# Two-layer transformer with latent attention, windowed attention, convolutional feed-forwards and norms

A Trainium2 kernel in raw Bass, and a series of changes to it. Each change is traced through the code, then its result is given.

SP streams weight chunks through four `raw` slots; ACT copies each chunk to `w_hi`, DVE subtracts to get `w_lo`, and PE multiplies both parts into alternating groups of PSUM banks. Most activations are split the same way through `cv` into high and low operands, counted by `operand_in_cv`, `operand_hi` and `operand_lo`. Pool adds up the squares for the norms and stages queries, keys and values for attention in two alternating slots. In attention PE runs scores two units ahead, while ACT and DVE handle the softmax and write `op_att`. Many buffers share bytes in the regions at `rg` and `ra`, and semaphore counts order every engine's use of them.

## The inputs

The reference program's inputs, by name, type and shape:

~~~text
x: float32 [1, 256, 2048]
positions: int32 [1, 256]
rel_bias: float32 [32, 32]
norm_mix: float32 [2, 2048]
norm_ffn: float32 [2, 2048]
mla_w_in: float32 [1, 2048, 1088]
mla_g_q: float32 [1, 512]
mla_g_kv: float32 [1, 512]
mla_w_qb: float32 [1, 512, 3072]
mla_w_kvb: float32 [1, 512, 4096]
mla_w_o: float32 [1, 2048, 2048]
swa_w_qkv: float32 [1, 2048, 2560]
swa_b_qkv: float32 [1, 2560]
swa_sinks: float32 [1, 32]
swa_w_o: float32 [1, 2048, 2048]
swa_b_o: float32 [1, 2048]
dil_w_qkv: float32 [1, 2048, 6144]
dil_w_o: float32 [1, 2048, 2048]
fox_w_in: float32 [1, 2048, 6160]
fox_b_f: float32 [1, 16]
fox_w_o: float32 [1, 2048, 2048]
ffn_w_in: float32 [2, 2048, 11264]
ffn_conv_w: float32 [2, 3, 11264]
ffn_conv_b: float32 [2, 11264]
ffn_w_out: float32 [2, 5632, 2048]
final_norm: float32 [2048]
~~~

## The kernel

This version passes the check below. Parts that the changes do not touch are left out, as marked.

~~~python
import math
from contextlib import ExitStack
import numpy as np
import concourse.bass as bass
from concourse import mybir
F32 = mybir.dt.float32
F32R = mybir.dt.float32r
I32 = mybir.dt.int32
ALU = mybir.AluOpType
ACT = mybir.ActivationFunctionType
P = 128
T = 256
D = 2048
KT = D // P
FF = 5632
FT = FF // P
RANK = 512
HEADS_A, NOPE, ROPE, VDIM = 16, 128, 64, 128
HEADS_B, KV_B, DH = 32, 4, 64
QKV_B = (HEADS_B + 2 * KV_B) * DH
EPS = 1e-6
NEG = -1e30
THETA = 10000.0
BUCKETS, MAX_DIST, WINDOW = 32, 2048, 128
SLOTS = 4
CH = 1024
EARLY = 2
AHEAD = 8
AHEAD_2 = 6
QCOLS = 2 * (NOPE + ROPE)
COLS = 512
PC_MIX, PC_FFN, PC_FIN, PC_GQ, PC_GKV, PC_BQKV, PC_BO = 0, 32, 64, 80, 84, 88, 108
PC_END0 = 124
PC_CONVW = 128
CT = 2 * FT
FFN_TURNS = FT // 4
PC_CONVB = PC_CONVW + 2 * 3 * CT
PC_END = PC_CONVB + 2 * CT
class Phase:
    def __init__(self, chunk0, chunks, group0, groups):
        self.c0, self.n, self.g0, self.ng = chunk0, chunks, group0, groups
        self.c1, self.g1 = chunk0 + chunks, group0 + groups
# ... lines 43 to 50 left out
PH, CHUNKS = phases()
OP0 = {"x": 0, "lat": 4, "a_out": 6, "f0_in": 10, "f0_out": 21, "b_out": 25, "f1_in": 29}
SQ0 = {"x": 0, "lat": 4, "a_out": 6, "f0_out": 10, "b_out": 14, "f1_out": 18}
NORM_SQ = [4, 5, 6, 10, 14, 18, 21]
UNITS_A, UNITS_B = HEADS_A // 2, HEADS_B // 2
def attention_banks(ph_out):
    scores = 4 * (ph_out.g0 % 2)
    return scores, 4 - scores, 6 - scores
OUT_BANKS = [(4 * (PH["f1_out"].g1 % 2) + 2 * k) % 8 for k in range(4)]
class Lin:
    def __init__(self, c, k=0, i=None):
        self.c, self.k, self.i = c, k, i
    def __add__(self, d):
        return Lin(self.c + d, self.k, self.i)
    def __sub__(self, d):
        return self + (-d)
    def times(self, m):
        return Lin(self.c * m, self.k * m, self.i)
    def over(self, d):
        assert self.i is None or self.k % d == 0
        return Lin(self.c // d, self.k // d, self.i)
    def mod(self, d):
        assert self.i is None or self.k % d == 0
        return self.c % d
    @property
    def v(self):
        return self.c if self.i is None else self.i * self.k + self.c
def sl(n, size):
    return slice(n.v, n.v + size) if n.i is None else bass.ds(n.v, size)
def repeat(eng, start, end, body):
    if end > start:
        with eng.Fori(start, end) as i:
            body(i)
class Steps:
    def __init__(self, eng, sem):
        self.eng, self.sem, self.n, self.at = eng, sem, 0, None
    def __call__(self, ins):
        ins.then_inc(self.sem, 1)
        self.n += 1
        return ins
    def sync(self):
        self.eng.wait_ge(self.sem, Lin(self.n, *(self.at or ())).v)
    def loop(self, start, end, per, body):
        n0 = self.n
        def inner(i):
            self.n, self.at = n0 - start * per, (per, i)
            body(i)
            assert self.n == n0 - start * per + per, f"steps in the loop: {self.n - n0 + start * per}"
# ... lines 99 to 101 left out
def build(nc, xt, positions, rel_bias, params, weights, swa_b_v, swa_sinks, c_ident, c_rot, c_invf, c_mask,
          c_onehot, out):
    bias_dram = nc.dram_tensor("bias_rows", [HEADS_B, P, 384], F32, kind="Internal").ap()
    top = [(nc.sbuf_base + 63) // 64 * 64]
    def region(nbytes):
        at = top[0]
        top[0] += (nbytes + 31) // 32 * 32
        assert top[0] <= nc.sbuf_usable_end, (top[0], nc.sbuf_usable_end)
        return at
    def place(name, shape, dt, at):
        return nc.alloc_sbuf_tensor_at(name, shape, dt, offset=at)
    def new(name, shape, dt=F32):
        return place(name, shape, dt, region(int(np.prod(shape[1:])) * 4))
# ... lines 115 to 143 left out
    st_q = place("st_q", [P, 2, 2, T], F32, ra + 9216)
    st_r = place("st_r", [P, 2, T], F32, ra + 13312)
    st_v = place("st_v", [P, 2, 2, T], F32, ra + 15360)
    mask = place("mask", [P, 384], F32, ra + 19456)
    k_rope = place("k_rope", [P, T], F32, ra + 20992)
    xr = place("xr", [P, 2, T], F32, ra + 22016)
    xc = place("xc", [P, 2, T], F32, ra + 24064)
    xk = place("xk", [P, T], F32, ra + 26112)
    brow = place("brow", [HEADS_B, 384], F32, ra + 27136)
    st_qb = place("st_qb", [P, 2, T], F32, ra + 9216)
    st_k = place("st_k", [P, 2, T], F32, ra + 11264)
    st_vb = place("st_vb", [P, 2, 2, DH], F32, ra + 15360)
    st_b = place("st_b", [P, 2, 2, T], F32, ra + 16384)
    k_both = place("k_both", [P, KV_B, T], F32, ra + 22016)
    rg = region(FT * 2 * T * 4)
    r_o = rg + 57344
    op_ffn = place("op_ffn", [P, FT, 2, T], F32R, rg)
    op_att = place("op_att", [P, KT, 2, T], F32R, r_o)
    op_lat = place("op_lat", [P, 8, 2, T], F32R, r_o)
    onehot = place("onehot", [BUCKETS + 1, 384], F32, rg + 20480)
    relb = place("relb", [BUCKETS + 1, HEADS_B], F32, rg + 22016)
    q_nope = place("q_nope", [P, HEADS_A, T], F32, rg)
    q_rope = place("q_rope", [P, UNITS_A, T], F32, rg + 16384)
    k_nope = place("k_nope", [P, HEADS_A, T], F32, rg + 24576)
    v_mla = place("v_mla", [P, 2, HEADS_A * VDIM], F32, rg + 40960)
    cos = place("cos", [P, T], F32, r_o + 16384)
    sin = place("sin", [P, T], F32, r_o + 17408)
    rot = place("rot", [P, P], F32, r_o + 18432)
    rsq = place("rsq", [P, T], F32, r_o + 18944)
    rsk = place("rsk", [P, T], F32, r_o + 19968)
    sqb = place("sqb", [P, T], F32, r_o + 20992)
    ang = place("ang", [P, T], F32, r_o + 22016)
    turn = place("turn", [P, T], F32, r_o + 23040)
    posi = place("posi", [P, T], I32, r_o + 24064)
    invf = place("invf", [P, 1], F32, r_o + 25088)
    q_win = place("q_win", [P, KT, T], F32, rg)
    win_bias = place("win_bias", [P, HEADS_B, T], F32, rg + 24576)
    v_win = cv[:, 2:4, :]
    bvrow = up[:, 0, 2:T + 2]
    ctx = ExitStack()
    with ctx:
        ps = ctx.enter_context(nc.psum_tensor("ps", [P, 8, 512], F32))
        def sem(name):
            return ctx.enter_context(nc.semaphore(name))
        x_in = [sem(f"x_in{q}") for q in range(4)]
        c_in = sem("c_in")
        par_in = sem("par_in")
        conv_in = sem("conv_in")
        rope_in = sem("rope_in")
        mask_in = sem("mask_in")
        bias_out = sem("bias_out")
        win_bias_in = sem("win_bias_in")
        sinks_in = sem("sinks_in")
        stored = sem("stored")
        const_set = sem("const_set")
        bias_row_product = sem("bias_row_product")
        brow_ready = sem("brow_ready")
        raw_full = [sem(f"raw_full{s}") for s in range(SLOTS)]
        hi_ready = sem("hi_ready")
        lo_ready = sem("lo_ready")
        chunk_used = sem("chunk_used")
        b_copied = sem("b_copied")
        banks_free = sem("banks_free")
        operand_in_cv = sem("operand_in_cv")
        operand_hi = sem("operand_hi")
        operand_lo = sem("operand_lo")
        squares_added = sem("squares_added")
        norm_sum = sem("norm_sum")
        norm_root_taken = sem("norm_root_taken")
        sqrt_done = sem("sqrt_done")
        dve_done = sem("dve_done")
        pool_done = sem("pool_done")
        lat_ready = sem("lat_ready")
        angle_ready = sem("angle_ready")
        trig_ready = sem("trig_ready")
        k_rope_ready = sem("k_rope_ready")
        rope_rotated = sem("rope_rotated")
        rope_read = sem("rope_read")
        q_ready = sem("q_ready")
        q_rope_ready = sem("q_rope_ready")
        v_ready = sem("v_ready")
        v_win_ready = sem("v_win_ready")
        k_ready = sem("k_ready")
        k_both_ready = sem("k_both_ready")
        nsink_ready = sem("nsink_ready")
        bias_staged = sem("bias_staged")
        q_placed = sem("q_placed")
        conv_ready = sem("conv_ready")
        silu_ready = sem("silu_ready")
        queries_staged = sem("queries_staged")
        values_staged = sem("values_staged")
        scores_done = sem("scores_done")
# ... lines 236 to 250 left out
        def _(sp):
            def x_tiles(q):
                sp.dma_start(h[:, 4 * q:4 * q + 4, :], xt[:, 4 * q * T:4 * (q + 1) * T]).then_inc(x_in[q], 16)
            def load(n, cols=CH):
                s = n.mod(SLOTS)
                if n.i is not None or n.c >= SLOTS:
                    sp.wait_ge(lo_ready, (n - (SLOTS - 1)).v)
                sp.dma_start(raw[s][:, 0:cols], weights[sl(n.times(P), P), 0:cols]).then_inc(raw_full[s], 16)
# ... lines 259 to 266 left out
            load(Lin(3))
            sp.dma_start(ident[:, :], c_ident).then_inc(c_in, 16)
            sp.dma_start(par[:, P:PC_END], params[:, P:PC_END]).then_inc(conv_in, 16)
            sp.dma_start(rot[:, :], c_rot).then_inc(rope_in, 16)
# ... lines 271 to 288 left out
        def _(pe):
            mm = nc.tensor.matmul
            def feature_tile(bank, whi, wlo, op, start, stop, cols=T):
                def high():
                    return mm(ps[:, bank, 0:2 * T], whi, op, start=start, stop=stop)
                def low():
                    return mm(ps[:, bank, 0:T], wlo, op[:, 0, :], start=False, stop=False)
# ... lines 296 to 320 left out
            def banks_of(g):
                if g.i is not None or g.c >= 2:
                    pe.wait_ge(banks_free, (g - 1).v)
                return 4 * g.mod(2)
            def sum_squares(norm, src, bank, cols=False):
                pe.wait_ge(squares_added, NORM_SQ[norm])
                z = mm(ps[:, bank, 0:T], ones[:, :], src[:, :], start=True, stop=True)
                if cols:
                    for half in range(2):
                        z = mm(ps[:, bank, T + half:T + half + 1], src[:, half * P:(half + 1) * P],
                               ones[:, 0:1], start=True, stop=True)
                z.then_inc(norm_sum, 1)
            ph = PH["a_in"]
            for g in range(2):
                for c in range(8):
                    if g == 0 and c % 2 == 0:
                        pe.wait_ge(operand_lo, OP0["x"] + c // 2 + 1)
                    if g == 1 and c == 0:
                        pe.wait_ge(norm_root_taken, 1)
                    w_chunk(Lin(ph.c0 + g * 8 + c), op_in, 2 * c, c == 0, c == 7,
                            banks_of(Lin(g)) if c == 0 else 4 * (g % 2)).then_inc(chunk_used, 1)
                    if g == 0 and c == 6:
                        sum_squares(0, sqa, 4)
                    if g == 1 and c == 3:
                        sum_squares(1, sqa, 2)
            banks_of(Lin(2))
            for c in range(2):
                n = Lin(ph.c0 + 16 + c)
                pe.wait_ge(lo_ready, (n + 1).v)
                for k in range(8):
                    w = slice(k * P, (k + 1) * P)
                    z = feature_tile(0, w_hi[n.mod(SLOTS)][:, w], w_lo[n.mod(SLOTS)][:, w],
                                     op_in[:, 8 * c + k, :, :], c == 0 and k == 0, c == 1 and k == 7)
                z.then_inc(chunk_used, 1)
            pe.wait_ge(brow_ready, 1)
            pe.wait_ge(banks_free, 2)
            pe.wait_ge(c_in, 16)
            mm(ps[0:HEADS_B, 6, 0:384], relb[:, :], onehot[:, :], start=True, stop=True).then_inc(bias_row_product, 1)
            ph = PH["a_q"]
            def rotate(r, bank, src):
                if r.i is not None or r.c >= 1:
                    pe.wait_ge(banks_free, (r + PH["a_q"].g0).v)
                    pe.wait_ge(rope_read, r.v)
                else:
                    pe.wait_ge(k_rope_ready, 1)
                mm(ps[:, bank, 0:T], rot[:, :], src, start=True, stop=True).then_inc(rope_rotated, 1)
            def q_group(k):
                b0 = 3 * (k + 1).mod(2)
                pe.wait_ge(banks_free, (k + (ph.g0 - 1)).v)
                for c in range(2):
                    n = k.times(2) + (ph.c0 + c)
                    s = n.mod(SLOTS)
                    pe.wait_ge(lo_ready, (n + 1).v)
                    for m in range(3):
                        for kt in range(2):
                            w = slice(kt * QCOLS + m * P, kt * QCOLS + (m + 1) * P)
                            z = feature_tile(b0 + m, w_hi[s][:, w], w_lo[s][:, w], op_lat[:, 2 * c + kt, :, :],
                                             c == 0 and kt == 0, c == 1 and kt == 1)
                    z.then_inc(chunk_used, 1)
            pe.wait_ge(operand_lo, OP0["lat"] + 1)
            q_group(Lin(0))
            pe.wait_ge(rope_in, 5 * 16)
# ... lines 383 to 387 left out
            def q_turn(i):
                for gi in range(2):
                    q_group(Lin(gi, 2, i))
                    rotate(Lin(gi, 2, i), 6, xr[:, (gi + 1) % 2, :])
# ... lines 392 to 396 left out
            ph = PH["a_kv"]
            pe.wait_ge(operand_lo, OP0["lat"] + 2)
            pe.wait_ge(rope_read, 7)
            pe.wait_ge(norm_root_taken, 3)
            def value_columns(w, k):
                return w[:, k * COLS:(k + 1) * COLS].rearrange("p (h c) -> p h c", h=2)[:, :, P:2 * P]
            def kv_turn(i, first=False):
                for gi in range(2):
                    g = Lin(ph.g0 + gi, 2, i)
# ... lines 406 to 417 left out
            def attention(u0, units, scores, values, banks, inputs, early):
                def score(u):
                    pe.wait_ge(queries_staged, (u + u0 + 1).v)
                    if u.i is not None or u.c >= 2:
                        pe.wait_ge(maxima_done, (u + u0 - 1).v)
                    scores(u, banks[0] + 2 * u.mod(2)).then_inc(scores_done, 1)
# ... lines 424 to 432 left out
                def value(u):
                    pe.wait_ge(probs_t_copied, (u + u0 + 1).v)
                    pe.wait_ge(values_staged, (u + u0 + 1).v)
                    if u.i is not None or u.c >= 2:
                        pe.wait_ge(outputs_lo, (u + u0 - 1).v)
                    values(u, banks[2] + u.mod(2)).then_inc(outputs_done, 1)
                def step(u, ahead=True):
                    if ahead:
                        score(u + 2)
                    turn_p(u)
                    value(u - 1)
                pe.wait_ge(banks_free, inputs.g1 - 1)
                score(Lin(0))
                score(Lin(1))
                score(Lin(2))
                pe.wait_ge(banks_free, inputs.g1)
                turn_p(Lin(0))
                step(Lin(1))
                repeat(pe, 1, units // 2 - 1, lambda i: [step(Lin(k, 2, i)) for k in range(2)])
                step(Lin(units - 2), ahead=False)
                pe.wait_ge(maxima_done, units + u0)
                early(0)
                step(Lin(units - 1), ahead=False)
                early(1)
                value(Lin(units - 1))
            def scores_a(u, bank):
                p = u.mod(2)
                for hh in range(2):
                    r = slice(64 * hh, 64 * hh + 64)
                    for q0, keys, o in ((0, P, 0), (P, T, P)):
                        o = ps[:, bank + hh, o:o + keys]
                        mm(o, st_q[:, p, hh, q0:q0 + P], k_nope[:, sl(u.times(2) + hh, 1), 0:keys],
                           start=True, stop=False)
                        z = mm(o, st_r[r, p, q0:q0 + P], k_rope[r, 0:keys], start=False, stop=True)
                return z
            def values_a(u, bank):
                p = u.mod(2)
                for hh in range(2):
                    v = slice(hh * VDIM, (hh + 1) * VDIM)
                    mm(ps[:, bank, hh * T:(hh + 1) * T], st_v[:, p, 0, v], probs_t[p][:, hh, 0:T],
                       start=True, stop=False)
                    z = mm(ps[:, bank, hh * T + P:(hh + 1) * T], st_v[:, p, 1, v], probs_t[p][:, hh, T:384],
                           start=False, stop=True)
                return z
            def early_chunk(ph, per_unit, u0):
                def chunk(c):
                    pe.wait_ge(outputs_lo, u0 + per_unit * (c + 1))
                    w_chunk(Lin(ph.c0 + c), op_att, 2 * c, c == 0, False, 4 * (ph.g0 % 2)).then_inc(chunk_used, 1)
                return chunk
            def groups(ph, op, kts, first_wait, norm=None, rs_cols=False, start=0, end=None):
                per = kts // 2
                turns = (ph.n // (2 * per)) if end is None else end
                def body(i, first=False):
                    for gi in range(2):
                        g = Lin(ph.g0 + gi, 2, i)
                        if first and gi == 1 and norm is not None:
                            pe.wait_ge(norm_root_taken, norm + 1)
                        b0 = banks_of(g)
                        for c in range(start if first and gi == 0 else 0, per):
# ... lines 492 to 500 left out
            def plain_groups(g, n, op, per):
                for gi in range(2):
                    b0 = banks_of(g + gi)
                    for c in range(per):
                        w_chunk(n + (gi * per + c), op, 2 * c, c == 0, c == per - 1, b0).then_inc(chunk_used, 1)
            def att_wait(done):
                return lambda c: pe.wait_ge(outputs_lo, done) if c == EARLY else None
            def op_wait(base):
                return lambda c: pe.wait_ge(operand_lo, base + c // 2 + 1) if c % 2 == 0 else None
            attention(0, UNITS_A, scores_a, values_a, attention_banks(PH["a_out"]), PH["a_kv"],
                      early_chunk(PH["a_out"], 1, 0))
            groups(PH["a_out"], op_att, KT, att_wait(UNITS_A), start=EARLY)
            groups(PH["f0_in"], op_in, KT, op_wait(OP0["a_out"]), norm=3)
            groups(PH["f0_out"], op_ffn, FT, op_wait(OP0["f0_in"]))
            ph = PH["b_in"]
            b0 = banks_of(Lin(ph.g0))
            for c in range(8):
                n = Lin(ph.c0 + c)
                op_wait(OP0["f0_out"])(c)
                w_chunk(n, op_in, 2 * c, c == 0, c == 7, b0, tiles=(0, 1))
                token_chunk(n, op_in, 2 * c, c == 0, c == 7, b0 + 2,
                            lambda w, k: w[:, k * COLS + T:(k + 1) * COLS]).then_inc(chunk_used, 1)
                if c == 4:
                    pe.wait_ge(banks_free, ph.g0)
                    sum_squares(4, sqa, 4 - b0, True)
            pe.wait_ge(norm_root_taken, 5)
            repeat(pe, 0, 2, lambda i: plain_groups(Lin(ph.g0 + 1, 2, i), Lin(ph.c0 + 8, 16, i), op_in, 8))
            def scores_b(u, bank):
# ... lines 529 to 547 left out
            groups(PH["b_out"], op_att, KT, att_wait(UNITS_A + UNITS_B), start=EARLY)
            groups(PH["f1_in"], op_in, KT, op_wait(OP0["b_out"]), norm=5)
            groups(PH["f1_out"], op_ffn, FT, op_wait(OP0["f1_in"]))
            def transposes(q, src, bank):
                pe.wait_ge(y_scaled, q + 1)
                for half in range(2):
                    if q == 3 and half == 1:
                        pe.wait_ge(norm_root_taken, 7)
                    for j in range(4):
                        z = nc.tensor.transpose(ps[:, bank + half, j * P:(j + 1) * P],
# ... lines 558 to 567 left out
            for half in range(2):
# ... lines 569 to 571 left out
                for j in range(4):
                    z = mm(o, cg[:, j, tokens], ones[:, 0:1], start=False, stop=j == 3)
            z.then_inc(norm_sum, 1)
            transposes(3, lambda j: cv[:, j, :], yb[3])
        @block.scalar
        def _(act):
            f = nc.scalar.activation
            def split(n, cols=CH):
                if n.i is None and n.c >= CHUNKS:
                    return
                s = n.mod(SLOTS)
                act.wait_ge(raw_full[s], (n.over(SLOTS).times(16) + 16).v)
                if n.i is not None or n.c >= SLOTS:
                    act.wait_ge(chunk_used, (n - (SLOTS - 1)).v)
                f(w_hi[s][:, 0:cols], raw[s][:, 0:cols], ACT.Copy).then_inc(hi_ready, 1)
            def b_half(g, last_chunk, tiles=4, bias=None):
                act.wait_ge(chunk_used, (last_chunk + 1).v)
                if g.i is not None or g.c >= 1:
                    act.wait_ge(banks_free, g.v)
                b0 = 4 * g.mod(2)
                if bias is None:
                    f(half_b[:, 0:tiles, :], ps[:, b0:b0 + tiles, T:2 * T], ACT.Copy).then_inc(b_copied, 1)
                    return
                for j in range(tiles):
                    z = f(half_b[:, j, :], ps[:, b0 + j, T:2 * T], ACT.Identity, bias=bias(j))
                z.then_inc(b_copied, 1)
            def op_high(k, dst):
                act.wait_ge(operand_in_cv, (k - 3).v)
                f(dst, cv[:, :, :], ACT.Copy).then_inc(operand_hi, 1)
            def norm_root(norm, dst, bank, width, scale=1.0, cols=None):
                act.wait_ge(norm_sum, norm + 1)
                act.wait_ge(const_set, 1)
                z = f(dst, ps[:, bank, 0:T], ACT.Sqrt, bias=eps[:, 1:2] if scale != 1.0 else eps[:, 0:1],
                      scale=1.0 / width / scale ** 2)
                if cols is not None:
                    z = f(rs_col[:, cols:cols + 2], ps[:, bank, T:T + 2], ACT.Sqrt, bias=eps[:, 0:1], scale=1.0 / width)
                z.then_inc(norm_root_taken, 1)
            act.wait_ge(par_in, 16)
            for q in range(4):
                act.wait_ge(x_in[q], 16)
                for m in range(4 * q, 4 * q + 4):
                    z = f(op_in[:, m, 0, :], h[:, m, :], ACT.Copy, scale=par[:, PC_MIX + m:PC_MIX + m + 1])
                z.then_inc(operand_hi, 1)
# ... lines 615 to 618 left out
            for c in range(AHEAD, ph.n + AHEAD_2):
                split(Lin(c), CH if c < ph.n else 2 * QCOLS)
                if c == 10:
                    norm_root(0, inv_rms[:, :], 4, D)
                if c == AHEAD + 1:
                    act.wait_ge(angle_ready, 1)
# ... lines 625 to 653 left out
            ph = PH["a_kv"]
            def kv_group(k, splits=True):
                g = k + ph.g0
                b0 = 4 * g.mod(2)
# ... lines 658 to 666 left out
            def attention(u0, units, banks, sinks, out_high, place_q=None):
# ... lines 668 to 680 left out
                def pt_copy(u):
                    act.wait_ge(probs_transposed, (u + u0 + 1).v)
                    if u.i is not None or u.c >= 2:
                        act.wait_ge(outputs_done, (u + u0 - 1).v)
                    f(probs_t[u.mod(2)][:, :, :], ps[:, banks[1]:banks[1] + 2, 0:384],
                      ACT.Copy).then_inc(probs_t_copied, 1)
                def o_high(u):
                    act.wait_ge(outputs_done, (u + u0 + 1).v)
                    out_high(u).then_inc(outputs_hi, 1)
                def step(u, ahead=True):
                    if u.i is not None or u.c >= 2:
                        o_high(u - 2)
# ... lines 693 to 754 left out
            def b_body(i):
                for j in range(16):
                    split(Lin(ph.c0 + AHEAD + SLOTS + j, 16, i))
                    if j in (7, 15):
                        b_half(Lin(ph.g0 + (j + 1) // 8, 2, i), Lin(ph.c0 + 8 + j, 16, i))
            repeat(act, 0, 2, b_body)
            banks = attention_banks(PH["b_out"])
            def place_q(u):
                if u.i is not None or u.c >= 2:
                    act.wait_ge(scores_done, (u + UNITS_A - 1).v)
                if u.i is None and u.c == 0:
                    act.wait_ge(banks_free, ph.g1 - 1)
                f(st_qb[:, u.mod(2), :], q_win[:, sl(u, 1), :], ACT.Copy).then_inc(q_placed, 1)
            def both_halves(dst, kv):
                for d in range(2):
                    z = f(dst[64 * d:64 * d + 64, :], cv[64 * (kv % 2):64 * (kv % 2) + 64, kv // 2, :], ACT.Copy)
                z.then_inc(k_both_ready, 1)
# ... lines 772 to 788 left out
            f(rs_col[:, 4:6], ps[:, OUT_BANKS[3] + 1, 0:2], ACT.Sqrt, bias=eps[:, 0:1],
              scale=1.0 / D).then_inc(norm_root_taken, 1)
            act.wait_ge(sqrt_done, 1)
            for half in range(2):
# ... lines 793 to 797 left out
        def _(dve):
            v = nc.vector
            done = Steps(dve, dve_done)
            def split(n, cols=CH):
                if n.i is None and n.c >= CHUNKS:
                    return
                s = n.mod(SLOTS)
                dve.wait_ge(hi_ready, (n + 1).v)
                v.tensor_tensor(w_lo[s][:, 0:cols], raw[s][:, 0:cols], w_hi[s][:, 0:cols].bitcast(F32),
                                ALU.subtract).then_inc(lo_ready, 1)
            def spread(a, tiles):
                return bass.AP(a.tensor, a.offset, [list(a.ap[0]), [0, tiles], [1, T]])
            def col(n):
                return par[:, sl(n, 1)]
            def gains(k, src, gain, tiles=4):
                if k.i is not None or k.c >= 1:
                    dve.wait_ge(operand_lo, k.v)
                for j in range(tiles):
                    z = v.tensor_scalar(cv[:, j, :], src(j), col(gain + j), None, ALU.mult)
                z.then_inc(operand_in_cv, 1)
            def op_low(k, dst, hi):
                dve.wait_ge(operand_hi, (k + 1).v)
                v.tensor_tensor(dst, cv[:, :, :], hi.bitcast(F32), ALU.subtract).then_inc(operand_lo, 1)
            def operand(k, op, tile0):
                op_low(k, op[:, sl(tile0, 4), 1, :], op[:, sl(tile0, 4), 0, :])
# ... lines 823 to 831 left out
            for c in range(SLOTS, AHEAD):
                split(Lin(c))
            def inverse(norm, dst):
                dve.wait_ge(norm_root_taken, norm + 1)
                for d in dst:
                    done(v.reciprocal(d, d))
                done.sync()
            def angles():
                dve.wait_ge(rope_in, 5 * 16)
                done(v.tensor_copy(turn[:, :], posi[:, :]))
                done.sync()
                done(v.tensor_scalar(ang[:, :], turn[:, :], invf[:, 0:1], None, ALU.mult))
                done.sync()
                magic = 1.5 * 2.0 ** 23
                done(v.tensor_scalar(turn[:, :], ang[:, :], 1.0 / (2 * math.pi), magic, ALU.mult, ALU.add))
                done.sync()
                done(v.tensor_scalar(turn[:, :], turn[:, :], magic, None, ALU.subtract))
                done.sync()
                c1 = 6.28125
                c2 = float(np.float32(np.round((2 * math.pi - c1) * 2 ** 20) / 2 ** 20))
                c3 = 2 * math.pi - c1 - c2
                for c in (c1, c2, c3):
                    done(v.scalar_tensor_tensor(ang[:, :], turn[:, :], -c, ang[:, :], ALU.mult, ALU.add))
                    done.sync()
                lim = 3.1415925
                done(v.tensor_scalar(sin[:, :], ang[:, :], lim, -lim, ALU.min, ALU.max))
                done(v.tensor_scalar(cos[:, :], ang[:, :], math.pi / 2, None, ALU.add))
                done.sync()
                done(v.tensor_scalar(turn[:, :], cos[:, :], math.pi, -2 * math.pi, ALU.is_gt, ALU.mult))
                done.sync()
                done(v.tensor_tensor(cos[:, :], cos[:, :], turn[:, :], ALU.add))
                done.sync()
                v.tensor_scalar(cos[:, :], cos[:, :], lim, -lim, ALU.min, ALU.max).then_inc(angle_ready, 1)
            def sum_banks(g, tiles, dst, src=None):
                dve.wait_ge(b_copied, (g + 1).v)
                b0 = 4 * g.mod(2)
                return v.tensor_tensor(dst, ps[:, b0:b0 + tiles, 0:T], half_b[:, 0:tiles, :], ALU.add)
            def over_rms(g, tiles, dst, r):
                sum_banks(g, tiles, dst).then_inc(banks_free, 1)
                dve.wait_ge(banks_free, (g + 1).v)
                return v.tensor_tensor(dst, dst, spread(r[:, :], tiles), ALU.mult)
            def scaled(g, tiles, dst, r):
                done(over_rms(g, tiles, dst, r))
                done.sync()
            def latent(g, r, gain):
                dve.wait_ge(operand_lo, OP0["lat"] + g)
                for j in range(4):
                    z = v.scalar_tensor_tensor(cv[:, j, :], cg[:, j, :], col(Lin(gain + j)), r[:, :], ALU.mult, ALU.mult)
                z.then_inc(operand_in_cv, 1)
            ph = PH["a_in"]
            for c in range(AHEAD, ph.n + AHEAD_2):
                split(Lin(c), CH if c < ph.n else 2 * QCOLS)
                if c == AHEAD:
                    angles()
                if c == 10:
                    inverse(0, [inv_rms[:, :]])
                if c == 11:
                    over_rms(Lin(0), 4, cg[:, :, :], inv_rms).then_inc(lat_ready, 1)
                    dve.wait_ge(lat_ready, 1)
                if c == 15:
                    inverse(1, [rsq[:, :]])
                    latent(0, rsq, PC_GQ)
                    operand(Lin(OP0["lat"]), op_lat, Lin(0))
                if c == 19:
                    dve.wait_ge(operand_in_cv, OP0["lat"] - 3)
                    over_rms(Lin(1), 4, cg[:, :, :], inv_rms).then_inc(lat_ready, 1)
                    dve.wait_ge(lat_ready, 2)
                if c == 21:
                    sum_banks(Lin(2), 1, xk[:, :]).then_inc(banks_free, 1)
                    dve.wait_ge(banks_free, 3)
                    v.tensor_tensor(xk[:, :], xk[:, :], inv_rms[:, :], ALU.mult).then_inc(k_rope_ready, 1)
            dve.wait_ge(k_rope_ready, 1)
            dve.wait_ge(trig_ready, 1)
            ph = PH["a_q"]
            def rope_finish(r, bank, x, dst):
                done(v.tensor_tensor(xc[:, 0, :], x, cos[:, :], ALU.mult))
                dve.wait_ge(rope_rotated, (r + 1).v)
                v.tensor_tensor(xc[:, 1, :], ps[:, bank, 0:T], sin[:, :], ALU.mult).then_inc(rope_read, 1)
                done.sync()
                dve.wait_ge(rope_read, (r + 1).v)
                v.tensor_tensor(dst, xc[:, 0, :], xc[:, 1, :], ALU.add).then_inc(q_rope_ready, 1)
                dve.wait_ge(q_rope_ready, (r + 1).v)
            def q_group(k, cols, last=False):
                dve.wait_ge(b_copied, (k + (ph.g0 + 1)).v)
                b0 = 3 * (k + 1).mod(2)
# ... lines 917 to 939 left out
            ph = PH["a_kv"]
            def kv_group(k, splits=True):
                g = k + ph.g0
                sum_banks(g, 2, k_nope[:, sl(k.times(2), 2), :]).then_inc(banks_free, 1)
                if splits:
                    for c in range(2):
                        split(k.times(2) + (ph.c0 + AHEAD_2 + c))
# ... lines 947 to 949 left out
            def attention(u0, units, banks, loop_steps, masked, sinks, out_low):
# ... lines 951 to 990 left out
                def low(u):
                    dve.wait_ge(outputs_hi, (u + u0 + 1).v)
                    out_low(u).then_inc(outputs_lo, 1)
                def step(u, ahead=True):
                    if ahead:
                        maxes(u + 1)
                    normal(u)
                    if u.i is not None or u.c >= 2:
                        low(u - 2)
# ... lines 1000 to 1015 left out
            def add_residual(g, tile0):
# ... lines 1017 to 1022 left out
                dve.wait_ge(banks_free, (g + 1).v)
            def residual(ph, kts, k0, gain, static=False):
                per = kts // 2
                turns = ph.n // (2 * per)
# ... lines 1027 to 1063 left out
            def ffn_in(ph, layer, k0):
                def body(i):
                    for j in range(16):
# ... lines 1067 to 1078 left out
                        if j == 13:
                            dve.wait_ge(silu_ready, Lin(FFN_TURNS * layer + 1, 1, i).v)
                            v.tensor_tensor(cv[:, :, :], cv[:, :, :], cg[:, :, :], ALU.mult).then_inc(operand_in_cv, 1)
                        if j == 15:
                            operand(Lin(k0, 1, i), op_ffn, Lin(0, 4, i))
# ... lines 1084 to 1087 left out
            inverse(3, [inv_rms[:, :]])
            dve.wait_ge(operand_lo, OP0["a_out"] + 4)
            dve.wait_ge(const_set, 2)
            dve.wait_ge(conv_in, 16)
# ... lines 1092 to 1094 left out
            ph = PH["b_in"]
            dve.wait_ge(operand_lo, OP0["f0_out"] + 4)
            for j in range(SLOTS):
                split(Lin(ph.c0 + AHEAD + j))
# ... lines 1099 to 1126 left out
            for c in range(SLOTS, AHEAD):
                split(Lin(PH["b_out"].c0 + c))
            residual(PH["b_out"], KT, OP0["b_out"], PC_FFN + KT)
            inverse(5, [inv_rms[:, :]])
            dve.wait_ge(operand_lo, OP0["b_out"] + 4)
            ffn_in(PH["f1_in"], 1, OP0["f1_in"])
            residual(PH["f1_out"], FT, None, None, static=True)
            for m in range(4):
                z = v.tensor_scalar(cv[:, m, :], h[:, KT - 4 + m, :], col(Lin(PC_FIN + KT - 4 + m)), None, ALU.mult)
            z.then_inc(y_scaled, 1)
            dve.wait_ge(norm_root_taken, 7)
            v.reciprocal(rs_col[:, 4:6], rs_col[:, 4:6]).then_inc(sqrt_done, 1)
            dve.wait_ge(sqrt_done, 1)
            for half in range(2):
                for q in (1, 3):
                    dve.wait_ge(y_transposed, 2 * q + half + 1)
                    v.tensor_scalar(yt[:, half, q * 512:(q + 1) * 512], ps[:, OUT_BANKS[q] + half, :],
                                    rs_col[:, 4 + half:5 + half], None, ALU.mult).then_inc(y_dve, 1)
        @block.gpsimd
        def _(pool):
            g_ = nc.gpsimd
            done = Steps(pool, pool_done)
            g_.memset(ones[:, :], 1.0)
            g_.memset(eps[:, 0:1], EPS)
            g_.memset(sqa[:, :], 0.0)
            g_.memset(eps[:, 1:2], EPS * (NOPE + ROPE)).then_inc(const_set, 1)
            def squares(src, tmp, acc, k):
                done(g_.tensor_tensor(tmp, src, src, ALU.mult))
                done.sync()
                for j in range(4):
                    z = g_.tensor_tensor(acc[:, :], acc[:, :], tmp[:, j, :], ALU.add)
                    if j < 3:
                        done(z)
                        done.sync()
                z.then_inc(squares_added, 1)
            pool.wait_ge(const_set, 1)
            for q in range(4):
                pool.wait_ge(x_in[q], 16)
                squares(h[:, 4 * q:4 * q + 4, :], up[:, :, 0:T], sqa, q)
                pool.wait_ge(squares_added, q + 1)
            pool.wait_ge(norm_sum, 1)
            done(g_.memset(sqa[:, :], 0.0))
            done(g_.memset(sqb[:, :], 0.0))
            done.sync()
            pool.wait_ge(rope_in, 5 * 16)
            g_.memset(relb[BUCKETS:BUCKETS + 1, :], 1.0).then_inc(brow_ready, 1)
            pool.wait_ge(brow_ready, 1)
            for g in range(2):
                pool.wait_ge(lat_ready, g + 1)
                squares(cg[:, :, :], up[:, :, 0:T], (sqa, sqb)[g], 4 + g)
                pool.wait_ge(squares_added, 5 + g)
            pool.wait_ge(norm_sum, 3)
            pool.wait_ge(chunk_used, PH["a_in"].c1)
            done(g_.memset(sqa[:, :], 0.0))
            pool.dma_start(mask[:, :], c_mask).then_inc(mask_in, 16)
            pool.wait_ge(q_ready, UNITS_A)
            pool.wait_ge(q_rope_ready, 1 + UNITS_A)
            def stage(u, u0, copies, read, staged, place):
                if u.i is not None or u.c >= 2:
                    pool.wait_ge(read, (u + u0 - 1).v)
                    g_.tensor_tensor(fence[:, place:place + 1], ones[:, 0:1], ones[:, 0:1], ALU.mult)
                copies(u, u.mod(2)).then_inc(staged, 1)
            def q_a(u):
                def copies(u, p):
                    g_.tensor_copy(st_q[:, p, :, :], q_nope[:, sl(u.times(2), 2), :])
                    return g_.tensor_copy(st_r[:, p, :], q_rope[:, sl(u, 1), :])
                stage(u, 0, copies, scores_done, queries_staged, 2 + u.mod(2))
            def v_a(u):
                def copies(u, p):
                    return g_.tensor_copy(st_v[:, p, :, :], v_mla[:, :, sl(u.times(T), T)])
                stage(u, 0, copies, outputs_done, values_staged, 4 + u.mod(2))
            def step_a(u):
                q_a(u + 2)
                v_a(u)
            q_a(Lin(0))
            q_a(Lin(1))
            pool.wait_ge(brow_ready, 2)
            pool.wait_ge(v_ready, PH["a_kv"].ng - 1)
            pool.dma_start(bias_dram, bass.AP(brow[:, :].tensor, brow[:, :].offset,
                                              [list(brow[:, :].ap[0]), [0, P], [1, 384]])).then_inc(bias_out, 16)
            pool.wait_ge(v_ready, PH["a_kv"].ng)
            v_a(Lin(0))
            q_a(Lin(2))
            step_a(Lin(1))
            repeat(pool, 1, UNITS_A // 2 - 1, lambda i: [step_a(Lin(k, 2, i)) for k in range(2)])
            v_a(Lin(UNITS_A - 2))
            v_a(Lin(UNITS_A - 1))
            def residual_squares(ph, sq0):
                def body(i):
                    for gi in range(2):
                        pool.wait_ge(banks_free, Lin(ph.g0 + gi + 1, 2, i).v)
                        squares(h[:, sl(Lin(4 * gi, 8, i), 4), :], cg[:, :, :], sqa, None)
                        pool.wait_ge(squares_added, Lin(sq0 + gi + 1, 2, i).v)
                done.loop(0, 2, 8, body)
            residual_squares(PH["a_out"], SQ0["a_out"])
            pool.wait_ge(norm_sum, 4)
            done(g_.memset(sqa[:, :], 0.0))
            g_.memset(up[:, :, 0:2], 0.0).then_inc(const_set, 1)
            done.sync()
            residual_squares(PH["f0_out"], SQ0["f0_out"])
            pool.wait_ge(norm_sum, 5)
# ... lines 1228 to 1240 left out
            def q_b(u, kv):
                def keys(u, p):
                    if kv is None:
                        return g_.tensor_tensor(fence[:, 10 + p:11 + p], ones[:, 0:1], ones[:, 0:1], ALU.mult)
                    pool.wait_ge(k_both_ready, KV_B + 1)
                    return g_.tensor_copy(st_k[:, p, :], k_both[:, sl(kv, 1), :])
                def biases(u, p):
                    return g_.tensor_copy(st_b[:, p, :, :], win_bias[:, sl(u.times(2), 2), :])
                stage(u, UNITS_A, keys, scores_done, queries_staged, 2 + u.mod(2))
                stage(u, UNITS_A, biases, maxima_done, bias_staged, 6 + u.mod(2))
            def v_b(u, kv):
                def copies(u, p):
                    if kv is None:
                        return g_.tensor_tensor(fence[:, 8 + p:9 + p], ones[:, 0:1], ones[:, 0:1], ALU.mult)
                    return g_.tensor_copy(st_vb[:, p, :, :], v_win[:, :, sl(kv.times(DH), DH)])
                stage(u, UNITS_A, copies, outputs_done, values_staged, 4 + u.mod(2))
            def turn_b(i, t=0, last=False):
                for k in range(4):
                    if not (last and k >= 2):
                        q_b(Lin(k + 2 + 4 * t, 4, i), Lin(t + 1, 1, i) if k >= 2 else None)
                    v_b(Lin(k + 4 * t, 4, i), Lin(t, 1, i) if k < 2 else None)
# ... lines 1262 to 1274 left out
def tables():
# ... lines 1276 to 1285 left out
    invf = np.tile(invf, P // half).reshape(P, 1)
# ... lines 1287 to 1298 left out
def kernel(**inputs):
# ... lines 1300 to 1345 left out
    for name, a in arrays.items():
        args.append(nc.dram_tensor(name, a.shape, mybir.dt.from_np(a.dtype), kind="ExternalInput").ap())
    y = nc.dram_tensor("y", (T, D), F32, kind="ExternalOutput").ap()
# ... lines 1349 to 1352 left out
~~~

## The check

Each version is built for the chip and then run in the instruction-level simulator with its race detector on. The run must end, and the outputs must be finite and agree with the reference within bounds. A version can fail by a data race (a PSUM bank conflict among them), a semaphore race, a deadlock, NaN or inf, wrong values, a read of memory that it has not written, or a refusal by the build. The simulator fills memory that was never written with NaN and refuses most reads of bytes that still belong to an earlier tile.

## Change 1, to the kernel above

~~~diff
--- before.py
+++ after.py
@@ -166,6 +166,7 @@
     q_rope = place("q_rope", [P, UNITS_A, T], F32, rg + 16384)
     k_nope = place("k_nope", [P, HEADS_A, T], F32, rg + 24576)
     v_mla = place("v_mla", [P, 2, HEADS_A * VDIM], F32, rg + 40960)
+    k_pad = place("k_pad", [P, 2, T], F32, r_o + 25600)
     cos = place("cos", [P, T], F32, r_o + 16384)
     sin = place("sin", [P, T], F32, r_o + 17408)
     rot = place("rot", [P, P], F32, r_o + 18432)
@@ -217,6 +218,7 @@
         angle_ready = sem("angle_ready")
         trig_ready = sem("trig_ready")
         k_rope_ready = sem("k_rope_ready")
+        k_pad_ready = sem("k_pad_ready")
         rope_rotated = sem("rope_rotated")
         rope_read = sem("rope_read")
         q_ready = sem("q_ready")
@@ -457,13 +459,14 @@
                 value(Lin(units - 1))
             def scores_a(u, bank):
                 p = u.mod(2)
+                if u.i is None and u.c == 0:
+                    pe.wait_ge(k_pad_ready, 1)
                 for hh in range(2):
-                    r = slice(64 * hh, 64 * hh + 64)
                     for q0, keys, o in ((0, P, 0), (P, T, P)):
                         o = ps[:, bank + hh, o:o + keys]
                         mm(o, st_q[:, p, hh, q0:q0 + P], k_nope[:, sl(u.times(2) + hh, 1), 0:keys],
                            start=True, stop=False)
-                        z = mm(o, st_r[r, p, q0:q0 + P], k_rope[r, 0:keys], start=False, stop=True)
+                        z = mm(o, st_r[:, p, q0:q0 + P], k_pad[:, hh, 0:keys], start=False, stop=True)
                 return z
             def values_a(u, bank):
                 p = u.mod(2)
@@ -1198,6 +1201,11 @@
             def step_a(u):
                 q_a(u + 2)
                 v_a(u)
+            done(g_.memset(k_pad[:, :, :], 0.0))
+            done.sync()
+            for hh in range(2):
+                z = g_.tensor_copy(k_pad[64 * hh:64 * hh + 64, hh, :], k_rope[64 * hh:64 * hh + 64, :])
+            z.then_inc(k_pad_ready, 1)
             q_a(Lin(0))
             q_a(Lin(1))
             pool.wait_ge(brow_ready, 2)
~~~

The change has Pool build k_pad, a zero-padded copy of k_rope's two halves, and has scores_a contract all partitions of st_r against it after waiting on k_pad_ready. Two things are to be checked: whether the memset and both copies into k_pad have landed once k_pad_ready reaches 1, and whether every scores_a read of k_pad precedes the op_att writes to the same bytes.

The memset counts on `pool_done` and `done.sync()` waits for it, so both copies start on zeroed bytes. `z` is the second copy. A Pool instruction completes when all eight Q7 cores have signalled, and each core works in order, so `k_pad_ready` at 1 covers the first copy too.

`k_pad` spans `r_o + 25600` to 27648. At 2048 bytes a tile these bytes lie in `op_att` tiles 12 and 13, unit 6. `o_high(6)` waits for `outputs_done` at 7, raised by `value(6)`, which PE issues after `score(7)`; matmuls complete in order. Both places hold for PE.

Pool itself goes straight on to `q_a(Lin(0))`, where `stage` skips its wait because `u.c` is 0. The Trainium skill's GPSIMD Engine Reference says a core starts the next instruction once its own share is done. The second copy starts at partition 64, so core 0 reads `k_rope` partitions 64-79. The 128-partition copy into `st_q` gives those partitions to core 4, which is idle in the 64-partition copy. Two cores read the same sixteen partitions with no wait between them, which is a race.

Verdict: it fails with a data race.

Result: the version failed with a data race.

~~~text
RaceCondition: Serialization hazard (Pool instruction with Q7 core 0 reading SBUF partitions 64-79 then Pool instruction with Q7 core 4 reading SBUF partitions 64-79): the earlier instruction is Pool instruction #47 and engine Pool is only synchronized with Pool instructions through #45 when the current instruction issues; two Q7 cores both reading, or both writing, the same 16 SBUF partitions at the same time can corrupt data and hang the Pool engine (seen on trn2 hardware). Make the Pool engine wait for the earlier instruction's completion before it issues the current one.
Earlier instruction:
I-11999 :  PL TensorCopy out=[dt.float32@k_pad_110_set+33024:[[512, 64], [1, 256]]] in=[dt.float32@k_rope_91_set+16384:[[256, 64], [1, 256]]]  update:S[k_pad_ready]++1
Current instruction:
[cut]
~~~

## Change 2, to the kernel above

~~~diff
--- before.py
+++ after.py
@@ -166,6 +166,7 @@
     q_rope = place("q_rope", [P, UNITS_A, T], F32, rg + 16384)
     k_nope = place("k_nope", [P, HEADS_A, T], F32, rg + 24576)
     v_mla = place("v_mla", [P, 2, HEADS_A * VDIM], F32, rg + 40960)
+    k_pad = place("k_pad", [P, 2, T], F32, r_o + 25600)
     cos = place("cos", [P, T], F32, r_o + 16384)
     sin = place("sin", [P, T], F32, r_o + 17408)
     rot = place("rot", [P, P], F32, r_o + 18432)
@@ -217,6 +218,7 @@
         angle_ready = sem("angle_ready")
         trig_ready = sem("trig_ready")
         k_rope_ready = sem("k_rope_ready")
+        k_pad_ready = sem("k_pad_ready")
         rope_rotated = sem("rope_rotated")
         rope_read = sem("rope_read")
         q_ready = sem("q_ready")
@@ -457,13 +459,14 @@
                 value(Lin(units - 1))
             def scores_a(u, bank):
                 p = u.mod(2)
+                if u.i is None and u.c == 0:
+                    pe.wait_ge(k_pad_ready, 1)
                 for hh in range(2):
-                    r = slice(64 * hh, 64 * hh + 64)
                     for q0, keys, o in ((0, P, 0), (P, T, P)):
                         o = ps[:, bank + hh, o:o + keys]
                         mm(o, st_q[:, p, hh, q0:q0 + P], k_nope[:, sl(u.times(2) + hh, 1), 0:keys],
                            start=True, stop=False)
-                        z = mm(o, st_r[r, p, q0:q0 + P], k_rope[r, 0:keys], start=False, stop=True)
+                        z = mm(o, st_r[:, p, q0:q0 + P], k_pad[:, hh, 0:keys], start=False, stop=True)
                 return z
             def values_a(u, bank):
                 p = u.mod(2)
@@ -1198,6 +1201,12 @@
             def step_a(u):
                 q_a(u + 2)
                 v_a(u)
+            done(g_.memset(k_pad[:, :, :], 0.0))
+            done.sync()
+            for hh in range(2):
+                z = g_.tensor_copy(k_pad[64 * hh:64 * hh + 64, hh, :], k_rope[64 * hh:64 * hh + 64, :])
+            z.then_inc(k_pad_ready, 1)
+            pool.wait_ge(k_pad_ready, 1)
             q_a(Lin(0))
             q_a(Lin(1))
             pool.wait_ge(brow_ready, 2)
~~~

The change fills a zero-padded k_pad from k_rope on Pool, which then waits on k_pad_ready itself, and scores_a multiplies full-height st_r by k_pad. Two things are to be checked: whether the bytes of k_pad stay free of op_att writes until the last scores_a read, and whether the k_pad_ready waits on Pool and PE order the whole fill before its first use.

`k_pad` takes 2048 bytes from `r_o + 25600`, which are `op_att[:, 12, 1, :]` and `op_att[:, 13, 0, :]`. `early_chunk` reads tiles from `2 * c` once unit c is done, so tiles 12 and 13 belong to unit 6. `o_high(6)` waits for `outputs_done` at 7, and `low(6)` waits for `outputs_hi` at 7. PE raises the seventh `outputs_done` in `step(Lin(units - 1), ahead=False)`, while `score(7)` is issued in step 5. By the Trainium skill's page TensorE: Matmul & The Clock Gate, matmuls complete in program order, so every read of `k_pad` is over by then.

Pool has waited for `q_rope_ready` at 9 before the fill, so `k_rope` is finished. `done.sync()` separates the memset from the copies. Each copy covers 64 partitions and uses cores 0-3, so no two cores meet on one partition. `k_pad_ready` rises with the second copy, which each core runs after the first. Pool's wait then holds back `q_a(Lin(0))`, and PE's wait holds back `score(0)`. The zero half of each `k_pad[:, hh, :]` adds nothing for the other head.

Verdict: it passes the check.

Result: the version passed the check.

## Change 3, to the kernel above

~~~diff
--- before.py
+++ after.py
@@ -883,9 +883,8 @@
                 split(Lin(c), CH if c < ph.n else 2 * QCOLS)
                 if c == AHEAD:
                     angles()
-                if c == 10:
-                    inverse(0, [inv_rms[:, :]])
                 if c == 11:
+                    dve.wait_ge(norm_root_taken, 1)
                     over_rms(Lin(0), 4, cg[:, :, :], inv_rms).then_inc(lat_ready, 1)
                     dve.wait_ge(lat_ready, 1)
                 if c == 15:
@@ -1149,6 +1148,7 @@
             g_.memset(ones[:, :], 1.0)
             g_.memset(eps[:, 0:1], EPS)
             g_.memset(sqa[:, :], 0.0)
+            g_.memset(sqb[:, :], 0.0)
             g_.memset(eps[:, 1:2], EPS * (NOPE + ROPE)).then_inc(const_set, 1)
             def squares(src, tmp, acc, k):
                 done(g_.tensor_tensor(tmp, src, src, ALU.mult))
~~~

The change removes the call inverse(0, [inv_rms[:, :]]), makes DVE wait on norm_root_taken before the first over_rms, and adds an early memset of sqb. Two things are to be checked: whether the early sqb memset touches only bytes that nothing else is using then, and whether inv_rms holds the reciprocal of the root when over_rms and the xk product multiply by it.

`sqb` occupies 1024 bytes from `r_o + 20992`. `rsk` ends where it begins and `ang` begins where it ends, at 22016; `op_lat` ends at 16384. `op_att` and `op_ffn` cover these bytes but are filled in later phases. Pool zeroes `sqb` again before `squares` adds into it, with each core on the same partitions. The early memset is harmless.

ACT runs `norm_root(0, inv_rms[:, :], 4, D)`, an `ACT.Sqrt`, so `inv_rms` receives the root of the mean square plus `EPS`. The removed call did `v.reciprocal(d, d)` on it. The new `dve.wait_ge(norm_root_taken, 1)` orders DVE after that write but changes no value. At c == 11 `over_rms` ends in `ALU.mult` by `spread(r[:, :], tiles)`, and at c == 21 `xk` is multiplied by `inv_rms[:, :]`. Both now multiply by the root where they should divide.

For the query latent, `squares` sees the scaled `cg`, and `rsq` takes the per-token factor out again. `xk` is released by `k_rope_ready` straight after its product. The rope keys are off by the mean square of each token, so the scores and the output are wrong.

Verdict: it gives wrong values.

Result: the version gave wrong values.

~~~text
output 0 (1, 256, 2048): relative error 3.668e-01 (under 2e-2 is asked for); farthest at (0, 131, 172): 15.331781387329102 for -5.354801654815674
~~~

## Change 4, to the kernel above

~~~diff
--- before.py
+++ after.py
@@ -354,7 +354,6 @@
                 z.then_inc(chunk_used, 1)
             pe.wait_ge(brow_ready, 1)
             pe.wait_ge(banks_free, 2)
-            pe.wait_ge(c_in, 16)
             mm(ps[0:HEADS_B, 6, 0:384], relb[:, :], onehot[:, :], start=True, stop=True).then_inc(bias_row_product, 1)
             ph = PH["a_q"]
             def rotate(r, bank, src):
@@ -596,7 +595,7 @@
                     z = f(half_b[:, j, :], ps[:, b0 + j, T:2 * T], ACT.Identity, bias=bias(j))
                 z.then_inc(b_copied, 1)
             def op_high(k, dst):
-                act.wait_ge(operand_in_cv, (k - 3).v)
+                act.wait_ge(operand_in_cv, (k + 1).v)
                 f(dst, cv[:, :, :], ACT.Copy).then_inc(operand_hi, 1)
             def norm_root(norm, dst, bank, width, scale=1.0, cols=None):
                 act.wait_ge(norm_sum, norm + 1)
~~~

The change drops PE's wait on c_in before the bias-row matmul and makes op_high wait for operand_in_cv to reach k + 1 instead of k - 3. Two things are to be checked: whether PE's remaining waits cover the loads of relb, onehot and ident before their use, and whether operand_in_cv can reach k + 1 by the time op_high(k) needs it.

The deleted wait on `c_in` counts the load of `ident`. The bias-row matmul reads `relb` and `onehot`, and PE still waits for `brow_ready` at 1, which Pool raises after five loads on `rope_in`. The deleted line stands after PE's loop over chunks 16 and 17, so what it exposes for `ident` lies beyond that loop.

ACT's four groups of scaled copies of `h` bring `operand_hi` to 4 without using `cv`. Operand 4 is the first through `cv`: at c == 15 DVE runs `latent(0, rsq, PC_GQ)`, which makes `operand_in_cv` 1. `operand(Lin(OP0["lat"]), op_lat, Lin(0))` then waits in `op_low` for `operand_hi` at 5. That increment is `op_high(4)`, which now waits for `operand_in_cv` at 5. DVE reaches `latent` for g = 1 only later, and it first waits for `operand_lo` at 5, which `op_low(4)` raises.

ACT waits for DVE and DVE for ACT. DVE has split chunks 0 to 15, so PE waits for `lo_ready` at 17, ahead of the bias-row matmul. The `over_rms` at c == 19 is never issued, so Pool waits for `lat_ready` at 2. The kernel deadlocks.

Verdict: it deadlocks.

Result: the version deadlocked.

~~~text
DeadlockException: Deadlock detected!
simulate(): machine quiescent with 51 timeline(s) still parked — deadlock:
  core 0 I-11977: parked on SemWait { wait: SyncWait { sync_type: semaphore, id: 134, ant_name: Some("lat_ready"), wait_mode: sem_ge_imm, wait_value: Some(2), wait_reg: None }, receive_overhead_ns: 35 }
  core 0 I-11979: parked on DeviceAcquire { device: Engine { engine: Pool, component: WAIT_STAGE }, role: OTHER, parts: DeviceParts { mask: 65535, mode: 0 } }
  core 0 I-11981: parked on DeviceAcquire { device: Engine { engine: Pool, component: WAIT_STAGE }, role: OTHER, parts: DeviceParts { mask: 65535, mode: 0 } }
  core 0 I-11983: parked on DeviceAcquire { device: Engine { engine: Pool, component: WAIT_STAGE }, role: OTHER, parts: DeviceParts { mask: 65535, mode: 0 } }
[cut]
~~~
